# A change to a kernel

A Trainium2 kernel in Tile. Each change is traced through the code before it is run; then its result is given, and at the end why.

## The inputs

From the reference program:

~~~python
D_MODEL = 1024
BATCH = 1
SEQ = 256
DEPTH = 1
HEAD_DIM = 64
HEADS_DIFF = 4
HEADS_MOBA = 8
N_HEADS_TOTAL = HEADS_DIFF + HEADS_MOBA
DIFF_WIDTH = HEADS_DIFF * 2 * HEAD_DIM
MOBA_WIDTH = HEADS_MOBA * HEAD_DIM
MIX_WIDTH = DIFF_WIDTH + MOBA_WIDTH
IN_PROJ_WIDTH = 3 * MIX_WIDTH
DIFF_Q_BLOCK = 128
MOBA_BLOCK = 256
MOBA_TOPK = 3
MOBA_Q_CHUNK = 16
NUM_BUCKETS = 32
MAX_DISTANCE = 2048
N_GROUPS = 4
EXPERTS_PER_GROUP = 8
N_EXPERTS = N_GROUPS * EXPERTS_PER_GROUP
EXPERTS_PER_TOKEN = 2
EXPERT_HIDDEN = 256
DISPATCH_CHUNK = 256
RMS_EPS = 1e-6
NEG_INF = -1e30
kernel_name = 'hybrid_diffattn_moba_hier_moe'
_drawn_inputs = setup_inputs
def setup_inputs(seed: int = 0) -> dict:
    key = jax.random.key(seed)
    ks = jax.random.split(key, 20)
    f32 = jnp.float32
    def nrm(k, shape, scale):
        return jax.random.normal(k, shape, f32) * scale
    def gain(k, shape):
        return 1.0 + 0.05 * jax.random.normal(k, shape, f32)
    return {
        'x': nrm(ks[0], (BATCH, SEQ, D_MODEL), 1.0),
        'norm1_g': gain(ks[1], (DEPTH, D_MODEL)),
        'w_in': nrm(ks[2], (DEPTH, D_MODEL, IN_PROJ_WIDTH), D_MODEL ** -0.5),
        'diff_q_g': gain(ks[3], (DEPTH, HEAD_DIM)),
        'diff_k_g': gain(ks[4], (DEPTH, HEAD_DIM)),
        'lambda_q1': nrm(ks[5], (DEPTH, HEAD_DIM), 0.1),
        'lambda_k1': nrm(ks[6], (DEPTH, HEAD_DIM), 0.1),
        'lambda_q2': nrm(ks[7], (DEPTH, HEAD_DIM), 0.1),
        'lambda_k2': nrm(ks[8], (DEPTH, HEAD_DIM), 0.1),
        'diff_sub_g': gain(ks[9], (DEPTH, 2 * HEAD_DIM)),
        'moba_q_g': gain(ks[10], (DEPTH, HEAD_DIM)),
        'moba_k_g': gain(ks[11], (DEPTH, HEAD_DIM)),
        'rel_bias': nrm(ks[12], (NUM_BUCKETS, N_HEADS_TOTAL), 0.5),
        'w_out': nrm(ks[13], (DEPTH, MIX_WIDTH, D_MODEL), MIX_WIDTH ** -0.5),
        'norm2_g': gain(ks[14], (DEPTH, D_MODEL)),
        'router_group': nrm(ks[15], (DEPTH, D_MODEL, N_GROUPS), D_MODEL ** -0.5),
        'router_expert': nrm(ks[16], (DEPTH, N_GROUPS, D_MODEL, EXPERTS_PER_GROUP), D_MODEL ** -0.5),
        'w_gate': nrm(ks[17], (DEPTH, N_EXPERTS, D_MODEL, EXPERT_HIDDEN), D_MODEL ** -0.5),
        'w_up': nrm(ks[18], (DEPTH, N_EXPERTS, D_MODEL, EXPERT_HIDDEN), D_MODEL ** -0.5),
        'w_down': nrm(ks[19], (DEPTH, N_EXPERTS, EXPERT_HIDDEN, D_MODEL), EXPERT_HIDDEN ** -0.5),
    }
def setup_inputs(seed=0):
    import zlib
    import numpy as np
    out = dict(_drawn_inputs(seed))
    spreads = {}
    factors = {'lambda_q1': 8.0, 'moba_q_g': 3.675, 'moba_k_g': 3.434}
    for name, (base, spread) in spreads.items():
        noise = np.random.default_rng([zlib.crc32(name.encode()), seed]).standard_normal(out[name].shape)
        drawn = base * np.exp(spread * noise) if base else spread * noise
        out[name] = __import__('jax').numpy.asarray(drawn.astype(out[name].dtype))
    for name, factor in factors.items():
        out[name] = (out[name] * factor).astype(out[name].dtype)
    return out
~~~

## The kernel

This version passes the check below. Parts that the changes do not touch are left out, as marked.

~~~python
from contextlib import ExitStack
import numpy as np
import concourse.bass as bass
import concourse.tile as tile
from concourse import mybir
from concourse._compat import with_exitstack
F32 = mybir.dt.float32
F32R = mybir.dt.float32r
BF16 = mybir.dt.bfloat16
I32 = mybir.dt.int32
U32 = mybir.dt.uint32
AF = mybir.ActivationFunctionType
ALU = mybir.AluOpType
AX = mybir.AxisListType
PSUM = bass.MemoryType.PSUM
DRAM = bass.MemoryType.DRAM
P = 128
S = 256
D = 1024
NC = S // P
KC = D // P
HD = 64
E = 32
HID = 256
CAP = 32
EPS = 1e-6
LAMBDA_INIT = 0.8 - 0.6 * float(np.exp(-0.3 * 0))
RING = 16
SPLIT = 4
LATE, LATE2 = 4, 2
SLOTS = RING + LATE + LATE2
CUTS = (0,256,512,768,896,1024)
OVER_E = 28
ROWS_Q = 4
A_COLS = {}
_n = 0
for _name, _w in (("ident", P), ("g1", KC), ("gq", 2), ("gk", 2), ("sub", 1), ("g2", KC), ("g2p", KC),
                  ("iota", E), ("iota1", CAP), ("tri", P), ("router", KC * 40), ("lam", 4 * HD)):
    A_COLS[_name] = (_n, _n + _w)
    _n += _w
A_KEPT, A_LAM = A_COLS["tri"][0], A_COLS["lam"][0]
NB = 384
@with_exitstack
def hybrid_layer_kernel(ctx: ExitStack, tc: tile.TileContext, x, xt, w_in, w_out, w_gate, w_up, w_down, smalls, relb, out):
    nc = tc.nc
    ring = ctx.enter_context(tc.tile_pool(name="ring", bufs=RING))
    per = ctx.enter_context(tc.tile_pool(name="per", bufs=1))
    dram = ctx.enter_context(tc.tile_pool(name="dram", bufs=1, space=DRAM))
    sm = per.tile([P, A_KEPT], F32, name="sm")
    x2 = per.tile([P, NC, D], F32, name="x2")
    rstd = per.tile([P, NC], F32, name="rstd")
    neglam = per.tile([P, 1], F32, name="neglam")
    def col(name, i=None):
        a, b = A_COLS[name]
        return sm[:, a:b] if i is None else sm[:, a + i : a + i + 1]
    ident = col("ident")
    nc.scalar.preload_act_table_set("natural_log_exp_and_others")
    head = A_COLS["gq"][0]
    nc.sync.dma_start(sm[:, :head], smalls[:, :head])
    zeros = per.tile([P, P], BF16, name="zeros")
    nc.vector.memset(zeros, 0.0)
    def rows4(w, r0, c0):
        return w[r0 : r0 + 512, c0 : c0 + 512].rearrange("(k p) f -> p k f", p=P)
    units = []
    for c0 in (0, 512, 1024, 1536, 2048, 2560):
        for hf in range(2):
            units.append((rows4(w_in, hf * 512, c0), 4, 1))
    for grp in range(2):
        for nh in range(2):
            units.append((rows4(w_out, grp * 512, nh * 512), 4, 1))
    place = {e: [0, 0, 0] for e in range(E)}
    def expert_unit(e, i):
        src = (w_gate, w_up, w_down)[i][e]
        place[e][i] = len(units)
        if i < 2:
            units.append((src.rearrange("(p k) f -> p k f", p=P), KC, 1))
        else:
            units.append((src.rearrange("(k p) f -> p k f", p=P), 2, 1))
    for e in range(E):
        expert_unit(e, 0)
# ... lines 81 to 87 left out
    tiles = []
    early = {"units": 2}
    used = {"ring": [], "late": [], "late2": []}
    size = {"ring": RING, "late": LATE, "late2": LATE2}
    pools = {"ring": ring}
    LATE_AT = (30, 31, 32, 33)
    def home(j):
        if j >= 16 + SLOTS:
            return home(j - SLOTS)
        if j in LATE_AT:
            return "late"
        return "late2" if j >= 16 + RING + LATE else "ring"
    def fill(i, limit=len(units)):
        while len(tiles) < limit:
            j = len(tiles)
            h = home(j)
            if h not in pools:
                return
            cap = size[h] - (3 if h == "ring" and over_at - RING <= i < over_at else 0)
            if len(used[h]) >= cap and used[h][len(used[h]) - cap] >= i:
                return
            src, k, parts = units[j]
            t = pools[h].tile([P, 2048], F32, name=f"u{j}", tag=h)
            tv = t.rearrange("p (k f) -> p k f", k=k)
            for q in range(parts):
                if j == 0:
                    ks = slice(q * k // parts, (q + 1) * k // parts)
                    nc.sync.dma_start(tv[:, ks], src[:, ks])
                    xt_load(2, 4) if q == 0 else xt_load(4, 8)
                elif j < len(units) - 1:
                    nc.sync.dma_start(tv, src)
                else:
                    for a, b in zip(CUTS, CUTS[1:]):
                        nc.sync.dma_start(tv[:, :, a:b], src[:, :, a:b])
            tiles.append(t)
            used[h].append(j)
    def unit(i, low=None):
        fill(i if low is None else low, max(i + 1, early["units"]))
        return tiles[i]
    def rms_scale(ss, n, width, out_ap, pool):
        v = pool.tile([P, width], F32, name="rv", tag="rv", bufs=2)
        nc.vector.tensor_scalar(v, ss, 1.0 / n, EPS, op0=ALU.mult, op1=ALU.add)
        y0 = pool.tile([P, width], F32, name="ry", tag="ry", bufs=2)
        nc.scalar.activation(y0, v, AF.Ln)
        nc.scalar.activation(y0, y0, AF.Exp, scale=-0.5)
        t = pool.tile([P, width], F32, name="rt", tag="rt", bufs=2)
        nc.vector.tensor_tensor(t, y0, y0, op=ALU.mult)
        nc.vector.tensor_tensor(t, t, v, op=ALU.mult)
        nc.vector.tensor_scalar(t, t, -0.5, 1.5, op0=ALU.mult, op1=ALU.add)
        nc.vector.tensor_tensor(out_ap, y0, t, op=ALU.mult)
    def keep_warm(n, tag):
        if n:
            t = ps.tile([P, 512], F32, name="warm", tag=tag)
        for _ in range(n):
            nc.tensor.matmul(t, zeros, zeros.unsqueeze(1).broadcast_to([P, 4, P]), start=True, stop=True)
    mix = ExitStack()
    work = ExitStack()
    pm = work.enter_context(tc.tile_pool(name="pm", bufs=1, side="right"))
    ps = ctx.enter_context(tc.tile_pool(name="ps", bufs=2, space=PSUM))
    with ExitStack() as att:
        pq = att.enter_context(tc.tile_pool(name="pq", bufs=1))
        tiny = att.enter_context(tc.tile_pool(name="tiny", bufs=4))
        pa = att.enter_context(tc.tile_pool(name="pa", bufs=1))
        pw = att.enter_context(tc.tile_pool(name="pw", bufs=2))
        pd = att.enter_context(tc.tile_pool(name="pd", bufs=1))
        pb = att.enter_context(tc.tile_pool(name="pb", bufs=2))
        xhs = [p.tile([P, KC // 2, S], F32R, name="xh") for p in (pd, pm)]
        xls = [p.tile([P, KC // 2, S], F32R, name="xl") for p in (pd, pm)]
        qT = pq.tile([P, 4, S], F32, name="qT")
        kT = pq.tile([P, 4, S], F32, name="kT")
        rb = pb.tile([33, 12 + NB], F32, name="rb", tag="bias", bufs=3)
        rsb = pb.tile([12, NB], F32, name="rsb", tag="bias", bufs=3)
        rdr = dram.tile([12, NB], F32, name="rdr")
        gks = tiny.tile([P, 2], F32, name="gks", tag="gks", bufs=1)
        gsub = tiny.tile([P, 1], F32, name="gsub", tag="gsub", bufs=1)
        state = {}
        xts = [t.rearrange("p k t -> p (k t)") for t in (qT, kT)]
        def xt_load(a, b):
            half, j = divmod(a, KC // 2)
            nc.sync.dma_start(xts[half][:, j * S : (j + b - a) * S], xt[:, a * S : b * S])
        def x_split(k):
            half, j = divmod(k, KC // 2)
            src = xts[half][:, j * S : (j + 1) * S]
            h = xhs[half][:, j, :]
            nc.scalar.activation(h, src, AF.Copy, scale=col("g1", k))
            nc.vector.scalar_tensor_tensor(xls[half][:, j, :], src, col("g1", k), h.bitcast(F32),
                                           op0=ALU.mult, op1=ALU.subtract)
        def x_norm():
            for c in range(NC):
                sq = pa.tile([P, D], F32, name="sq", tag="vt")
                ss = tiny.tile([P, 1], F32, name="ss", tag="ss")
                nc.scalar.activation(sq, x2[:, c, :], AF.Square, accum_out=ss)
                rms_scale(ss, D, 1, rstd[:, c : c + 1], tiny)
        def scalars():
            lsc = tiny.tile([P, HD], F32, name="lsc", tag="lsc", bufs=1)
            ls = tiny.tile([P, 2], F32, name="ls", tag="ls", bufs=1)
            for i in range(2):
                a = i * 2 * HD
                nc.vector.tensor_tensor(lsc, lam[:, a : a + HD], lam[:, a + HD : a + 2 * HD], op=ALU.mult)
                nc.vector.tensor_reduce(ls[:, i : i + 1], lsc, axis=AX.X, op=ALU.add)
            nc.scalar.activation(ls, ls, AF.Exp)
            nc.vector.scalar_tensor_tensor(neglam, ls[:, 1:2], -LAMBDA_INIT, ls[:, 0:1], op0=ALU.add, op1=ALU.subtract)
            nc.vector.scalar_tensor_tensor(gks, col("gq"), HD**-0.5, col("gk"), op0=ALU.mult, op1=ALU.mult)
            nc.vector.tensor_scalar(gsub, col("sub"), 1.0 - LAMBDA_INIT, None, op0=ALU.mult)
        def bias_table():
            pb = ps.tile([P, 512], F32, name="pb", tag="tr")
            nc.tensor.matmul(pb[:12, :NB], rb[:, :12], rb[:, 12:], start=True, stop=True)
            nc.vector.tensor_copy(rsb, pb[:12, :NB])
            nc.sync.dma_start(rdr, rsb)
        def bias_loads():
            state["bias"] = [bias_tile(h0, nc.sync) for h0 in (0, 2, 4)]
        def bias_tile(h0, eng):
            t = pb.tile([P, 2, 256], F32, name="bias", tag="bias", bufs=3)
            src = bass.AP(tensor=rdr.tensor, offset=rdr.offset + h0 * NB, ap=[[1, P], [NB, 2], [1, 256]])
            eng.dma_start(t, src)
            return t
        def stage(u, k):
            raw = unit(u)[:, k * 512 : (k + 1) * 512]
            hi = pm.tile([P, 512], F32R, name="hi", tag="hi", bufs=SPLIT)
            lo = pm.tile([P, 512], F32R, name="lo", tag="lo", bufs=SPLIT)
            nc.scalar.activation(hi, raw, AF.Copy)
            (nc.gpsimd if u * 4 + k in (0,3,) else nc.vector).tensor_tensor(lo, raw, hi.bitcast(F32), op=ALU.subtract)
            return hi, lo
        def product_calls(hls, c, k0, first, last, pp, cols=slice(0, 512)):
            pp = pp[:, : cols.stop - cols.start]
            for kk, (hi, lo) in enumerate(hls):
                half, k = divmod(k0 + kk, KC // 2)
                ah = xhs[half][:, k, c * P : (c + 1) * P]
                al = xls[half][:, k, c * P : (c + 1) * P]
                for i, (a, w) in enumerate(((ah, hi), (al, hi), (ah, lo))):
                    yield lambda a=a, w=w, kk=kk, i=i: nc.tensor.matmul(
                        pp, a, w[:, cols], start=first and kk == 0 and i == 0, stop=last and kk == len(hls) - 1 and i == 2)
        def products(*args):
            for call in product_calls(*args):
                state["mm"] = call()
        def new_pp():
            return [ps.tile([P, 512], F32, name="pp", tag="pp") for _ in range(NC)]
        def post_qk(pps, g):
            ss = tiny.tile([P, NC, 8], F32, name="ssq", tag="ssq")
            raws = []
            for c in range(NC):
                raw = pb.tile([P, 8, HD], F32, name="qk", tag="qk", bufs=2)
# ... lines 230 to 234 left out
            for c in range(NC):
                sq = ps.tile([P, 512], F32, name="sq", tag="lg")
                nc.scalar.activation(sq, raws[c].rearrange("p h d -> p (h d)"), AF.Square)
                nc.vector.tensor_reduce(ss[:, c, :], sq.rearrange("p (h d) -> p h d", h=8), axis=AX.X, op=ALU.add)
            r = tiny.tile([P, NC, 8], F32, name="rq", tag="rq")
# ... lines 240 to 243 left out
        def heads_transposed(raws, dst, gscale):
            for c in range(NC):
                pt = ps.tile([P, 512], F32, name="pt", tag="tr")
                flat = raws[c].rearrange("p h d -> p (h d)")
                for j in range(4):
                    nc.tensor.transpose(pt[:, j * P : (j + 1) * P], flat[:, j * P : (j + 1) * P], ident)
                nc.scalar.activation(
                    dst[:, :, c * P : (c + 1) * P], pt.rearrange("p (j t) -> p j t", j=4), AF.Copy,
                    scale=1.0 if gscale is None else gscale)
        def post_v(pps):
            state["vt"] = dst = pa.tile([P, NC, 512], F32, name="vt", tag="vt")
            for c in range(NC):
                nc.scalar.activation(dst[:, c, :], pps[c], AF.Copy, scale=rstd[:, c : c + 1])
        def backward(ap):
            (ps_, pn), (_, n_) = ap.ap
            return bass.AP(tensor=ap.tensor, offset=ap.offset + n_ - 1, ap=[[ps_, pn], [-1, n_]])
        def step_a(g, hp):
            bt = state["bias"][hp // 2 if g == 0 else 2 + hp]
            lgs = [ps.tile([P, 512], F32, name="lg", tag="lg") for _ in range(2)]
            n = pw.tile([P, 2, 384], F32, name="n", tag="n", bufs=2)
# ... lines 264 to 270 left out
            for c in range(NC):
                nk = (c + 1) * P
                cs = slice(c * P, c * P + nk)
                mn = tiny.tile([P, 2], F32, name="mn", tag="mn")
                s = tiny.tile([P, 2], F32, name="s", tag="s")
# ... lines 276 to 281 left out
                rr = tiny.tile([P, 2], F32, name="rr", tag="rr")
# ... lines 283 to 286 left out
                else:
                    nc.vector.tensor_copy(state["rinv"][:, c, hp : hp + 1], rr[:, 0:1])
                    f = tiny.tile([P, 1], F32, name="f", tag="f")
                    nc.vector.scalar_tensor_tensor(f, s[:, 0:1], neglam, rr[:, 1:2], op0=ALU.mult, op1=ALU.mult)
                    nc.vector.scalar_tensor_tensor(n[:, 0, cs], n[:, 1, cs], f, n[:, 0, cs], op0=ALU.mult, op1=ALU.add)
        def step_b(g, hp):
            for m in range(1 if g == 0 else 2):
                pt = ps.tile([P, 512], F32, name="pt", tag="tr")
                for i in range(3):
                    nc.tensor.transpose(pt[:, i * P : (i + 1) * P], state[("n", g, hp)][:, m, i * P : (i + 1) * P], ident)
                w = pw.tile([P, 384], F32, name="wT", tag="wT", bufs=4)
                if m == 0:
                    nc.scalar.activation(w, pt[:, :384], AF.Copy)
                else:
                    nc.vector.tensor_copy(w, pt[:, :384])
                state[("wT", g, hp, m)] = w
        def step_c(g, hp):
# ... lines 304 to 310 left out
            at = ps.tile([P, 512], F32, name="at", tag="av")
# ... lines 312 to 321 left out
        def begin():
            state["av"] = [ps.tile([P, 512], F32, name="av", tag="av") for _ in range(NC)]
            state["rinv"] = tiny.tile([P, NC, 4], F32, name="rinv", tag="rinv")
        def finish():
            r = state["rinv"]
            r2 = tiny.tile([P, NC, 4], F32, name="r2", tag="r2")
            ss = tiny.tile([P, NC, 4], F32, name="ssa", tag="ssa")
            yt = pa.tile([P, NC, 512], F32, name="y", tag="vt")
# ... lines 330 to 336 left out
                nc.vector.tensor_reduce(ss[:, c, :], state["av"][c].rearrange("p (h d) -> p h d", h=4), axis=AX.X, op=ALU.add)
# ... lines 338 to 341 left out
        def transposed():
            for c in range(NC):
                flat = state["y"][c].rearrange("p h d -> p (h d)")
                pt = ps.tile([P, 512], F32, name="pt", tag="tr")
                for j in range(4):
                    nc.tensor.transpose(pt[:, j * P : (j + 1) * P], flat[:, j * P : (j + 1) * P], ident)
                pv = pt.rearrange("p (j t) -> p j t", j=4)
                h = xhs[0][:, :, c * P : (c + 1) * P]
                l = xls[0][:, :, c * P : (c + 1) * P]
                nc.scalar.activation(h, pv, AF.Copy, scale=gsub)
                nc.vector.scalar_tensor_tensor(l, pv, gsub, h.bitcast(F32), op0=ALU.mult, op1=ALU.subtract)
# ... lines 353 to 361 left out
        lam = pw.tile([P, 2, 384], F32, name="n", tag="n", bufs=2).rearrange("p m t -> p (m t)")[:, : 4 * HD]
        nc.sync.dma_start(lam, smalls[:, A_LAM : A_LAM + 4 * HD])
        def all_units():
            early["units"] = len(units)
        def attention(g, hp):
            return lambda: step_a(g, hp), lambda: step_b(g, hp), lambda: step_c(g, hp)
        (a0, b0, c0), (a1, b1, c1), (a2, b2, c2), (a3, b3, c3) = [attention(0, hp) for hp in range(4)]
        (d0, e0, f0), (d1, e1, f1), (d2, e2, f2), (d3, e3, f3) = [attention(1, hp) for hp in range(4)]
        def more_bias():
            state["bias"].append(bias_tile(2 * len(state["bias"]), nc.gpsimd))
# ... lines 372 to 379 left out
        def staged(i):
            for j in range(2 * i + SPLIT - 2, 2 * i + SPLIT):
                if j < 64:
                    ahead.append(stage(j // 4, j % 4))
            return [ahead.pop(0) for _ in range(2)]
# ... lines 385 to 410 left out
        for nh in range(2):
# ... lines 412 to 421 left out
    pools["late"] = ctx.enter_context(tc.tile_pool(name="late", bufs=LATE, reuse_waits="tile"))
    xq = ctx.enter_context(tc.tile_pool(name="xq", bufs=1, reuse_waits="tile"))
    x2q = xq.tile([P, NC, KC, P], F32, name="x2q")
    rt = ctx.enter_context(tc.tile_pool(name="rt", bufs=1, reuse_waits="tile"))
    ss2 = rt.tile([P, NC, 3], F32, name="ss2")
    xr = mix.enter_context(tc.tile_pool(name="xr", bufs=1, reuse_waits="tile"))
    tr = xr.tile([P, A_LAM - A_KEPT], F32, name="tr")
    nc.gpsimd.dma_start(tr, smalls[:, A_KEPT:A_LAM])
    tri = xr.tile([P, P], BF16, name="tri")
# ... lines 431 to 434 left out
    pls = [ps.tile([P, 512], F32, name="pl", tag="lg") for _ in range(NC)]
    sel = [{} for _ in range(NC)]
    def small(name, w, dt=F32, pool=None, tag=None, bufs=2):
        return (pool or rt).tile([P, w], dt, name=name, tag=tag or name, bufs=bufs)
    def added(c, n0, n, pp):
        for h in range(0, n, 256):
            dst = x2[:, c, n0 + h : n0 + h + 256]
            nc.vector.tensor_tensor(dst, dst, pp[:, h : h + 256], op=ALU.add)
            a = (n0 + h) // KC
            nc.gpsimd.tensor_copy(x2q[:, c, :, a : a + 256 // KC], dst.rearrange("t (p k) -> t k p", k=KC))
    def turned(c, n0, n, m):
        calls, xTs = [], []
        for h in range(n // m):
            pt = ps.tile([P, 512], F32, name="pt", tag="tr")[:, :m]
            src = x2[:, c, n0 + h * m : n0 + (h + 1) * m]
            dst = xr.tile([P, 2, P], F32, name="xT", tag="xT", bufs=3)
            def call(j, src=src, pt=pt, dst=dst, h=h):
                r = nc.tensor.transpose(pt[:, j * P : (j + 1) * P], src[:, j * P : (j + 1) * P], ident)
                if j == m // P - 1:
                    flat = dst.rearrange("p j t -> p (j t)")[:, :m]
                    if h == 1:
                        nc.vector.tensor_copy(flat, pt)
                    else:
                        nc.scalar.activation(flat, pt, AF.Copy)
                return r
# ... lines 460 to 463 left out
    def routed(c, n0, xTs):
        for j, (xT, i) in enumerate(xTs):
            k = n0 // P + j
            yield lambda k=k, xT=xT, i=i: nc.tensor.matmul(
                pls[c][:, :40], xT[:, i, :], rw[:, k, :], start=k == 0, stop=k == KC - 1)
    def squared(c, n0, n, pp, part):
        nc.scalar.activation(pp[:, :n], x2[:, c, n0 : n0 + n], AF.Square, accum_out=ss2[:, c, part : part + 1])
    def in_order(*calls):
        for call in calls:
            with tc.issue_after(state["mm"].ins):
                state["mm"] = call()
    def select(c):
        pl, d = pls[c], sel[c]
        gm, gi, pen = small("gm", 8), small("gi", 8, U32, xr), small("pen", 4, F32, xr)
        Lm, em, ei = small("Lm", E, F32, None, "t32", 3), small("em", 8), small("ei", 8, U32, xr)
        oh, mb = small("oh", 2 * E, BF16).rearrange("p (i e) -> p i e", i=2), small("mb", E, F32, None, "t32", 3)
        nc.vector.max(gm, pl[:, 32:40])
        nc.vector.max_index(gi, gm, pl[:, 32:40])
        nc.vector.tensor_tensor(pen, gi[:, 0:1].broadcast_to([P, 4]), col("iota")[:, 0:4], op=ALU.not_equal)
        nc.vector.scalar_tensor_tensor(
            Lm.rearrange("p (g e) -> p g e", g=4), pen.unsqueeze(2).broadcast_to([P, 4, 8]), -1.0e30,
            pl[:, 0:32].rearrange("p (g e) -> p g e", g=4), op0=ALU.mult, op1=ALU.add)
        nc.vector.max(em, Lm)
        nc.vector.max_index(ei, em, Lm)
        nc.vector.tensor_tensor(oh, ei[:, 0:2].unsqueeze(2).broadcast_to([P, 2, E]),
                                col("iota").unsqueeze(1).broadcast_to([P, 2, E]), op=ALU.is_equal)
        d["oh"] = oh
        prk = pl[:, 64 : 64 + E]
        in_order(*[lambda c2=c2, i=i: nc.tensor.matmul(
            prk, tri if c2 == c else ones, sel[c2]["oh"][:, i, :], start=c2 == 0 and i == 0, stop=c2 == c and i == 1)
            for c2 in range(c + 1) for i in range(2)])
        nc.vector.tensor_tensor(mb, oh[:, 0, :], oh[:, 1, :], op=ALU.add)
        nc.vector.scalar_tensor_tensor(R1[:, c, :], prk, 1.0, mb, op0=ALU.add, op1=ALU.mult)
        d.update(gm=gm, em=em)
    def token_scale(c):
        sst = small("sst", 1)
        nc.vector.tensor_tensor(sst, ss2[:, c, 0:1], ss2[:, c, 1:2], op=ALU.add)
        if c == 1:
            nc.vector.tensor_tensor(sst, sst, ss2[:, c, 2:3], op=ALU.add)
        rms_scale(sst, D, 1, rstd[:, c : c + 1], rt)
    def weights(c):
        r2, d = rstd[:, c : c + 1], sel[c]
        gm, em, oh = d["gm"], d["em"], d["oh"]
        ngm, gs, ge, ee, w1, w2 = (small(n, w, F32, ew) for n, w in (
            ("ngm", 2), ("gs", 1), ("ge", 4), ("ee", 1), ("w1", 1), ("w2", 1)))
        wa = small("wa", E, F32, None, "t32", 3)
        nc.vector.scalar_tensor_tensor(ngm[:, 0:1], gm[:, 0:1], -1.0, r2, op0=ALU.mult, op1=ALU.mult)
        nc.vector.scalar_tensor_tensor(ngm[:, 1:2], em[:, 0:1], -1.0, r2, op0=ALU.mult, op1=ALU.mult)
        nc.scalar.activation(ge, pls[c][:, 32:36], AF.Exp, bias=ngm[:, 0:1], scale=r2, accum_out=gs)
        nc.scalar.activation(ee, em[:, 1:2], AF.Exp, bias=ngm[:, 1:2], scale=r2)
        nc.vector.tensor_scalar(w1, ee, 1.0, gs, op0=ALU.add, op1=ALU.mult)
        nc.vector.reciprocal(w1, w1)
        nc.vector.tensor_tensor(w2, w1, ee, op=ALU.mult)
        nc.vector.tensor_scalar(wa, oh[:, 1, :], w2, None, op0=ALU.mult)
        nc.vector.scalar_tensor_tensor(W[:, c, :], oh[:, 0, :], w1, wa, op0=ALU.mult, op1=ALU.add)
    u = 16
    G = 4
    x2p = x2.rearrange("t c (p k) -> t c k p", k=KC)
    g2p = A_COLS["g2p"][0]
    def places(g, c):
        p = ew.tile([P, G, CAP], F32, name="Pm", tag="Pm", bufs=2)
        r = R1[:, c, g * G : (g + 1) * G].unsqueeze(2).broadcast_to([P, G, CAP])
        it = col("iota1").unsqueeze(1).broadcast_to([P, G, CAP])
        nc.vector.tensor_tensor(p, r, it, op=ALU.is_equal)
        ps_ = ew.tile([P, G * CAP], F32, name="Ps", tag="Ps", bufs=2)
        state["ps"] = nc.vector.tensor_scalar(ps_, p.rearrange("p g s -> p (g s)"), rstd[:, c : c + 1], None, op0=ALU.mult)
        return p, ps_
    def gathered(st, q4, pg, a, b):
        state["xe"] = nc.vector.tensor_tensor(
            st["xe"][:, q4 * 4 : q4 * 4 + 4, a:b], pg.rearrange("p (j t) -> p j t", j=4)[:, :, a:b],
            sm[:, g2p + q4 * 4 : g2p + q4 * 4 + 4].unsqueeze(2).broadcast_to([P, 4, b - a]), op=ALU.mult)
    def prep(g):
        st = {"g": g}
        st["P"] = [places(g, c) for c in range(NC)]
        st["xe"] = ew.tile([P, KC, G * CAP], F32, name="xe", tag="xe", bufs=1)
        for q4 in range(2):
            pg = ps.tile([P, 512], F32, name="pg", tag="tr")
            for j in range(4):
                for c in range(NC):
                    pe(nc.tensor.matmul(pg[:, j * P : (j + 1) * P], x2q[:, c, q4 * 4 + j, :], st["P"][c][1],
                                        start=c == 0, stop=c == NC - 1))
            gathered(st, q4, pg, 0, P)
        return st
    def weighted(st):
        g = st["g"]
        pt = ps.tile([P, 512], F32, name="ptr", tag="tr")
        for c in range(NC):
            q = st["P"][c][1].rearrange("p (g s) -> p g s", g=G)
            nc.vector.tensor_tensor(q, st["P"][c][0],
                                    W[:, c, g * G : (g + 1) * G].unsqueeze(2).broadcast_to([P, G, CAP]), op=ALU.mult)
            pe(nc.tensor.transpose(pt[:, c * P : (c + 1) * P], q.rearrange("p g s -> p (g s)"), ident))
        if g < E // G - 1:
            st["pT"] = ex.tile([P, S], F32, name="pT", tag="pT")
            st["o"] = ex.tile([P, D], F32, name="oG", tag="oG")
        else:
            t = pools["late"].tile([P, 2048], F32, name="oL", tag="late")
            st["o"], st["pT"] = t[:, :D], t[:, D : D + S]
        nc.scalar.activation(st["pT"], pt[:, :S], AF.Copy)
    def pe(call):
        state["mm"] = tc.keep_in_program_order(call)
    def half(e, st, i, low):
        j0 = (e % G) * CAP
        t = unit(place[e][i], low)
        wv = t.rearrange("p (k f) -> p k f", k=KC)
        pg = ps.tile([P, 512], F32, name="pgu", tag="pp")
        for r in range(KC // ROWS_Q):
            for q in range(ROWS_Q):
                k = q * (KC // ROWS_Q) + r
                pe(nc.tensor.matmul(pg[q * CAP : (q + 1) * CAP, :HID], st["xe"][:, k, j0 : j0 + CAP], wv[:, k, :],
                                    start=r == 0, stop=r == KC // ROWS_Q - 1, tile_position=(0, q * CAP)))
        return t, pg
    def gate(e, st):
        t, pg = half(e, st, 0, place[e - 1][0] if e else None)
        st["parts"] = t
        nc.scalar.activation(t[:, :HID], pg[:, :HID], AF.Copy)
        return t
    def up(e, st, t):
        _, pg = half(e, st, 1, place[e][0])
        nc.vector.tensor_copy(t[:, HID : 2 * HID], pg[:, :HID])
    def folded(t):
        pt = ps.tile([P, 512], F32, name="ptr", tag="tr")
        for j in range(4):
            pe(nc.tensor.transpose(pt[:, j * P : (j + 1) * P], t[:, j * P : (j + 1) * P], ident))
        parts = pt.rearrange("p (j q s) -> p j s q", j=4, q=ROWS_Q)
        gu = ew.tile([P, 4, CAP], F32, name="gu", tag="gu", bufs=1)
        nc.vector.tensor_reduce(gu[:, :2], parts[:, :2], axis=AX.X, op=ALU.add)
        nc.scalar.activation(gu[:, :2], gu[:, :2], AF.Silu)
        nc.vector.tensor_reduce(gu[:, 2:], parts[:, 2:], axis=AX.X, op=ALU.add)
        hT = ew.tile([P, 2, CAP], F32, name="hT", tag="hT", bufs=2)
        nc.vector.tensor_tensor(hT, gu[:, :2], gu[:, 2:], op=ALU.mult)
        return hT
    def warmed(n, tag):
        t = ps.tile([P, 512], F32, name="warm", tag=tag)
        for _ in range(n):
            pe(nc.tensor.matmul(t, zeros, zeros.unsqueeze(1).broadcast_to([P, 4, P]), start=True, stop=True))
    def down(e, st, hT, low):
        j0 = (e % G) * CAP
        dv = unit(place[e][2], low).rearrange("p (c n) -> p c n", c=2)
        pd = ps.tile([P, 512], F32, name="pd", tag="tr")
        for c in range(2):
            for j in range(4):
                pe(nc.tensor.matmul(pd[j * 32 : (j + 1) * 32, :256], hT[:, c, :], dv[:, c, j * 256 : (j + 1) * 256],
                                    start=c == 0, stop=c == 1, tile_position=(0, j * 32)))
        for j in range(4):
            dst = st["o"][j0 : j0 + CAP, j * 256 : (j + 1) * 256]
            if j % 2 == 0:
                nc.scalar.activation(dst, pd[j * 32 : (j + 1) * 32, :256], AF.Copy)
            else:
                nc.vector.tensor_copy(dst, pd[j * 32 : (j + 1) * 32, :256])
    y = []
    def combined(st, c, nh):
        pe(nc.tensor.matmul(y[c][nh], st["pT"][:, c * P : (c + 1) * P], st["o"][:, nh * 512 : (nh + 1) * 512],
                            start=st["g"] == 0, stop=st["g"] == E // G - 2))
        if st["g"] == E // G - 2:
            dst = x2[:, c, nh * 512 : (nh + 1) * 512]
            nc.vector.tensor_tensor(dst, dst, y[c][nh], op=ALU.add)
    def combine(st):
        if not y:
            y.extend([ps.tile([P, 512], F32, name="y", tag=t) for t in ("lg", "av")] for _ in range(NC))
        for c in range(NC):
            for nh in range(2):
                combined(st, c, nh)
    def last(e, st, hT):
        j0 = (e % G) * CAP
        dv = unit(place[e][2]).rearrange("p (c n) -> p c n", c=2)
        def first(j):
            pd = ps.tile([P, 512], F32, name="pd", tag="pp")
            a, b = CUTS[j], CUTS[j + 1]
            for c in range(2):
                pe(nc.tensor.matmul(pd[j0 : j0 + CAP, : b - a], hT[:, c, :], dv[:, c, a:b],
                                    start=c == 0, stop=c == 1, tile_position=(0, j0)))
            nc.scalar.activation(st["o"][j0 : j0 + CAP, a:b], pd[j0 : j0 + CAP, : b - a], AF.Copy)
        first(0)
        for j in range(len(CUTS) - 1):
            if j < len(CUTS) - 2:
                first(j + 1)
            cs = slice(CUTS[j], CUTS[j + 1])
            w = CUTS[j + 1] - CUTS[j]
            for c in range(NC):
                py = ps.tile([P, 512], F32, name="py", tag="lg" if c == 0 else "av")
                pe(nc.tensor.matmul(py[:, :w], st["pT"][:, c * P : (c + 1) * P], st["o"][:, cs], start=True, stop=True))
                nc.vector.tensor_tensor(x2[:, c, cs], x2[:, c, cs], py[:, :w], op=ALU.add)
            nc.sync.dma_start(out[:, cs].rearrange("(c p) n -> p c n", p=P), x2[:, :, cs])
    def overflow():
        rv = nc.values_load(flag[0:1, 0:1], min_val=0, max_val=S)
        used["ring"] += [over_at - 1] * 3
        with tc.If(rv > CAP):
            tA = ring.tile([P, 2048], F32, name="tA", tag="ring")
            tW = ring.tile([P, 2048], F32, name="tW", tag="ring")
            tH = ring.tile([P, 2048], F32, name="tH", tag="ring")
            xT = tA.rearrange("p (k t) -> p k t", k=KC)
            xn = tW.rearrange("p (c k t) -> p c k t", c=NC, k=KC)
            for c in range(NC):
                nc.scalar.activation(xn[:, c], x2p[:, c], AF.Copy, scale=rstd[:, c : c + 1])
                for q4 in range(2):
                    pt = ps.tile([P, 512], F32, name="ptr", tag="tr")
                    for j in range(4):
                        nc.tensor.transpose(pt[:, j * P : (j + 1) * P], xn[:, c, q4 * 4 + j, :], ident)
                    nc.vector.tensor_tensor(
                        xT[:, q4 * 4 : q4 * 4 + 4, c * P : (c + 1) * P], pt.rearrange("p (j t) -> p j t", j=4),
                        sm[:, g2p + q4 * 4 : g2p + q4 * 4 + 4].unsqueeze(2).broadcast_to([P, 4, P]), op=ALU.mult)
            hv = tH[:, 0:512].rearrange("p (c t) -> p c t", c=2)
            sv = tH[:, 512:1024].rearrange("p (c t) -> p c t", c=2)
            wo = tH[:, 1024 : 1024 + NC * E].rearrange("p (c e) -> p c e", c=NC)
            wc = tH[:, 1152 : 1152 + NC]
            for c in range(NC):
                nc.vector.scalar_tensor_tensor(wo[:, c, :], R1[:, c, :], CAP + 0.5, W[:, c, :], op0=ALU.is_gt, op1=ALU.mult)
            with tc.For_i(0, E, 1) as ie:
                for i, wsrc in enumerate((w_gate, w_up)):
                    nc.sync.dma_start(tW.rearrange("p (k f) -> p k f", k=KC),
                                      wsrc[bass.ds(ie, 1)].rearrange("a (p k) f -> p (a k) f", p=P))
                    wv = tW.rearrange("p (k f) -> p k f", k=KC)
                    for c in range(2):
                        ph = ps.tile([P, 512], F32, name="ph", tag="pp")
                        for k in range(KC):
                            nc.tensor.matmul(ph[:, :S], wv[:, k, c * P : (c + 1) * P], xT[:, k, :], start=k == 0, stop=k == KC - 1)
                        if i == 0:
                            nc.scalar.activation(sv[:, c, :], ph[:, :S], AF.Silu)
                        else:
                            nc.vector.tensor_tensor(hv[:, c, :], sv[:, c, :], ph[:, :S], op=ALU.mult)
                nc.sync.dma_start(tW.rearrange("p (c n) -> p c n", c=2),
                                  w_down[bass.ds(ie, 1)].rearrange("a (c p) n -> p (a c) n", p=P))
                wv = tW.rearrange("p (c n) -> p c n", c=2)
                for c in range(NC):
                    nc.vector.tensor_copy(wc[:, c : c + 1], wo[:, c, bass.ds(ie, 1)])
                    for nh in range(2):
                        py = ps.tile([P, 512], F32, name="py", tag="tr")
                        for kc in range(2):
                            nc.tensor.matmul(py, hv[:, kc, c * P : (c + 1) * P], wv[:, kc, nh * 512 : (nh + 1) * 512],
                                             start=kc == 0, stop=kc == 1)
                        dst = x2[:, c, nh * 512 : (nh + 1) * 512]
                        nc.vector.scalar_tensor_tensor(dst, py, wc[:, c : c + 1], dst, op0=ALU.mult, op1=ALU.add)
    st = {"g": 0, "P": []}
    for nh, c in ((0, 1), (0, 0), (1, 0)):
        if (nh, c) != (0, 0):
            hls = [h for b in range(2) for h in staged(28 + nh * 2 + b)]
        pp = ps.tile([P, 512], F32, name="pp", tag="pp")
# ... lines 701 to 709 left out
    ppa, ppb, *pgs = [ps.tile([P, 512], F32, name="pp", tag=t) for t in ("pp", "av", "av", "pp")]
# ... lines 711 to 719 left out
    ew = ctx.enter_context(tc.tile_pool(name="ew", bufs=2, side="right", reuse_waits="tile"))
    ones = ew.tile([P, P], BF16, name="ones", bufs=1)
    nc.gpsimd.memset(ones, 1.0)
    W = ew.tile([P, NC, E], F32, name="W", bufs=1)
    R1 = ew.tile([P, NC, E], F32, name="R1", bufs=1)
    flag = ew.tile([P, 1], I32, name="flag", bufs=1)
    pools["late2"] = ctx.enter_context(tc.tile_pool(name="late2", bufs=LATE2, side="right", reuse_waits="tile"))
# ... lines 727 to 735 left out
    for c in range(NC):
# ... lines 737 to 740 left out
        if c == 1:
            mix.close()
            ex = ctx.enter_context(tc.tile_pool(name="ex", bufs=1, reuse_waits="tile"))
            st["xe"] = ew.tile([P, KC, G * CAP], F32, name="xe", tag="xe", bufs=1)
        calls = [lambda k=k, c=c: nc.tensor.matmul(
            pgs[k // 4][:, k % 4 * P : k % 4 * P + P], x2q[:, c, k, :], st["P"][c][1],
            start=False, stop=c == 1 and k % 4 == 3) for k in range(KC)]
        if c == 0:
            in_order(*calls[:4])
            held = calls[4:]
        else:
            in_order(*held, *calls)
    for a, b in ((0, CAP), (CAP, G * CAP)):
        for q4 in range(2):
            gathered(st, q4, pgs[q4], a, b)
    t = gate(0, st)
    up(0, st, t)
    with tc.issue_after(state["ps"].ins):
        for c in range(NC):
            weights(c)
    pc = pls[1][:, 128 : 128 + E]
    for c in range(NC):
        for i in range(2):
            pe(nc.tensor.matmul(pc, ones, sel[c]["oh"][:, i, :], start=c == 0 and i == 0, stop=c == NC - 1 and i == 1))
    cm = small("cm", 1)
    with tc.issue_after(state["ps"].ins):
        nc.vector.tensor_reduce(cm, pc, axis=AX.X, op=ALU.max)
        nc.vector.tensor_copy(flag, cm)
    before, queue = None, []
    for e in range(1, E):
        g, i = divmod(e, G)
# ... lines 772 to 774 left out
        t = gate(e, st)
        queue.append((e - 1, old, folded(old_t)))
        if i == 2 and g > 0:
            combine(before)
        up(e, st, t)
        if i == G - 1 and g < E // G - 1:
            nxt = prep(g + 1)
        if i == 2:
            weighted(st)
        if e == E - 1:
            warmed(2, "lg")
        if e > 1:
            down(*queue.pop(0), place[e][0])
        if e == OVER_E:
            overflow()
    hT = folded(t)
    down(*queue.pop(0), place[E - 1][0])
    warmed(2, "lg")
    last(E - 1, st, hT)
_OUTS = [((1, 256, 1024), "float32")]
def _bucket_onehot():
    i = np.arange(NB)
    dist = i - 127
    n = np.maximum(dist, 0)
    nf = np.maximum(n, 1).astype(np.float64)
    large = 16 + (np.log(nf / 16) / np.log(2048 / 16) * 16 + 1e-9).astype(np.int64)
    b = np.where(n < 16, n, np.minimum(large, 31))
    oh = np.zeros((33, NB), np.float32)
    oh[b, i] = 1.0
    oh[:, dist < 0] = 0.0
    oh[32, dist < 0] = 1.0
    return oh
def _layout(inputs):
    a = {k: np.asarray(v) for k, v in inputs.items()}
    def pk(v):
        return v.reshape(KC, P).T
    def two(v):
        return np.concatenate([v, v])
    def rows(v):
        return np.broadcast_to(v[None, :], (P, v.shape[0]))
    idx = np.arange(P)
    parts = {
        "ident": np.eye(P, dtype=np.float32),
        "g1": pk(a["norm1_g"][0]),
        "gq": np.stack([two(a["diff_q_g"][0]), two(a["moba_q_g"][0])], 1),
        "gk": np.stack([two(a["diff_k_g"][0]), two(a["moba_k_g"][0])], 1),
        "sub": a["diff_sub_g"][0][:, None],
        "lam": rows(np.concatenate([a["lambda_q1"][0], a["lambda_k1"][0], a["lambda_q2"][0], a["lambda_k2"][0]])),
        "g2": pk(a["norm2_g"][0]),
        "g2p": a["norm2_g"][0].reshape(P, KC),
        "tri": (idx[:, None] < idx[None, :]).astype(np.float32),
        "iota": rows(np.arange(E, dtype=np.float32)),
        "iota1": rows(np.arange(1, CAP + 1, dtype=np.float32)),
        "router": np.concatenate(
            [a["router_expert"][0].transpose(1, 0, 2).reshape(D, E), a["router_group"][0], a["router_group"][0]], 1
        ).reshape(KC, P, 40).transpose(1, 0, 2).reshape(P, KC * 40),
    }
    smalls = np.concatenate([parts[n] for n in A_COLS], 1).astype(np.float32, copy=False)
    relb = np.concatenate(
        [np.concatenate([a["rel_bias"], np.full((1, 12), -1e30, np.float32)], 0), _bucket_onehot()], 1)
    return {
        "x": a["x"][0], "xt": a["x"][0].reshape(S, KC, P).transpose(2, 1, 0).reshape(P, KC * S), "w_in": a["w_in"][0], "w_out": a["w_out"][0], "w_gate": a["w_gate"][0],
        "w_up": a["w_up"][0], "w_down": a["w_down"][0], "smalls": smalls, "relb": relb,
    }
def kernel(**inputs):
    import concourse.bacc as _bacc
    from concourse.bass_utils import run_bass_kernel_spmd as _run
    nc = _bacc.Bacc("TRN2", target_bir_lowering=False, num_devices=1)
    arrays, args = {}, []
    for name, a in _layout(inputs).items():
        a = np.ascontiguousarray(a)
        arrays[f"in_{name}_dram"] = a
        args.append(nc.dram_tensor(f"in_{name}_dram", a.shape, mybir.dt.from_np(a.dtype), kind="ExternalInput").ap())
    outs = []
    for i, (shape, dtype) in enumerate(_OUTS):
        outs.append(nc.dram_tensor(f"out_{i}_dram", shape, mybir.dt.from_np(np.dtype(dtype)), kind="ExternalOutput").ap())
# ... lines 851 to 855 left out
~~~

## The check

Each version is built for the chip and then run in the instruction-level simulator with its race detector on. The run must end, and the outputs must be finite and agree with the reference within bounds. A version can fail by a data race, a semaphore race, a deadlock, NaN or inf, wrong values, a read of memory that it has not written, or a refusal by the build. The simulator fills memory that was never written with NaN and refuses most reads of bytes that still belong to an earlier tile. Tile gives a tile its slot at its first write; tiles of one tag take their slots in the order in which the code first writes them, while other ready work may be reordered; a deadlock over slots is found when the kernel is built. The race detector takes semaphore waits and drains, with what follows from them, as order. Queue order serves between TensorE's matmuls and transposes, except in the row-tile case below; on another engine it does not order a compute instruction's write after an earlier compute instruction's read, whatever the distance. It also counts as data races, when nothing orders them, two engines on one PSUM bank and 32-partition quadrant, reads included; two matmuls from different row tiles of one tiling mode into one bank and quadrant; and two Pool instructions in which different Q7 cores both read or both write the same 16 partitions, the cores being counted from each operand's start partition. A wait on an engine's compute instruction covers its earlier compute instructions. Most reads of SBUF or PSUM bytes last written under another tensor's name are refused, padding included.

## Change 1, to the kernel above

~~~diff
--- before.py
+++ after.py
@@ -29,7 +29,7 @@
 SPLIT = 4
 LATE, LATE2 = 4, 2
 SLOTS = RING + LATE + LATE2
-CUTS = (0,256,512,768,896,1024)
+CUTS = ((0, 0, 1024), (1, 0, 512), (1, 512, 1024))
 OVER_E = 28
 ROWS_Q = 4
 A_COLS = {}
@@ -117,8 +117,8 @@
                 elif j < len(units) - 1:
                     nc.sync.dma_start(tv, src)
                 else:
-                    for a, b in zip(CUTS, CUTS[1:]):
-                        nc.sync.dma_start(tv[:, :, a:b], src[:, :, a:b])
+                    for c, a, b in CUTS:
+                        nc.sync.dma_start(tv[:, c, a:b], src[:, c, a:b])
             tiles.append(t)
             used[h].append(j)
     def unit(i, low=None):
@@ -518,6 +518,7 @@
         nc.vector.scalar_tensor_tensor(W[:, c, :], oh[:, 0, :], w1, wa, op0=ALU.mult, op1=ALU.add)
     u = 16
     G = 4
+    CROSS = ((0, 0), (2, 0), (1, 1), (3, 1), (1, 0), (3, 0), (0, 1), (2, 1))
     x2p = x2.rearrange("t c (p k) -> t c k p", k=KC)
     g2p = A_COLS["g2p"][0]
     def places(g, c):
@@ -544,20 +545,30 @@
                                         start=c == 0, stop=c == NC - 1))
             gathered(st, q4, pg, 0, P)
         return st
+    def weighted_last(st):
+        t = pools["late"].tile([P, 2048], F32, name="oL", tag="late")
+        st["o"], st["pT"] = t[:, :D].rearrange("p (i n) -> p i n", i=G), t[:, D:].rearrange("p (i t) -> p i t", i=G)
+        for i in range(G):
+            pt = ps.tile([P, 512], F32, name="ptr", tag="tr")
+            for c in range(NC):
+                q = st["P"][c][1].rearrange("p (j s) -> p j s", j=G)
+                e = st["g"] * G + i
+                nc.vector.tensor_scalar(q, st["P"][c][0][:, i : i + 1, :].broadcast_to([P, G, CAP]),
+                                        W[:, c, e : e + 1], None, op0=ALU.mult)
+                pe(nc.tensor.transpose(pt[:, c * P : (c + 1) * P], q.rearrange("p j s -> p (j s)"), ident))
+            nc.scalar.activation(st["pT"][:, i, :], pt[:, :S], AF.Copy)
     def weighted(st):
         g = st["g"]
+        if g == E // G - 1:
+            return weighted_last(st)
         pt = ps.tile([P, 512], F32, name="ptr", tag="tr")
         for c in range(NC):
             q = st["P"][c][1].rearrange("p (g s) -> p g s", g=G)
             nc.vector.tensor_tensor(q, st["P"][c][0],
                                     W[:, c, g * G : (g + 1) * G].unsqueeze(2).broadcast_to([P, G, CAP]), op=ALU.mult)
             pe(nc.tensor.transpose(pt[:, c * P : (c + 1) * P], q.rearrange("p g s -> p (g s)"), ident))
-        if g < E // G - 1:
-            st["pT"] = ex.tile([P, S], F32, name="pT", tag="pT")
-            st["o"] = ex.tile([P, D], F32, name="oG", tag="oG")
-        else:
-            t = pools["late"].tile([P, 2048], F32, name="oL", tag="late")
-            st["o"], st["pT"] = t[:, :D], t[:, D : D + S]
+        st["pT"] = ex.tile([P, S], F32, name="pT", tag="pT")
+        st["o"] = ex.tile([P, D], F32, name="oG", tag="oG")
         nc.scalar.activation(st["pT"], pt[:, :S], AF.Copy)
     def pe(call):
         state["mm"] = tc.keep_in_program_order(call)
@@ -596,54 +607,63 @@
         t = ps.tile([P, 512], F32, name="warm", tag=tag)
         for _ in range(n):
             pe(nc.tensor.matmul(t, zeros, zeros.unsqueeze(1).broadcast_to([P, 4, P]), start=True, stop=True))
+    def down_product(hT, dv, pd, cs, js):
+        for c in cs:
+            for j in js:
+                pe(nc.tensor.matmul(pd[j * 32 : (j + 1) * 32, :256], hT[:, c, :], dv[:, c, j * 256 : (j + 1) * 256],
+                                    start=c == 0, stop=c == 1, tile_position=(0, j * 32)))
     def down(e, st, hT, low):
-        j0 = (e % G) * CAP
+        i = e % G
         dv = unit(place[e][2], low).rearrange("p (c n) -> p c n", c=2)
         pd = ps.tile([P, 512], F32, name="pd", tag="tr")
-        for c in range(2):
-            for j in range(4):
-                pe(nc.tensor.matmul(pd[j * 32 : (j + 1) * 32, :256], hT[:, c, :], dv[:, c, j * 256 : (j + 1) * 256],
-                                    start=c == 0, stop=c == 1, tile_position=(0, j * 32)))
+        down_product(hT, dv, pd, range(2), range(4))
+        if st["g"] == E // G - 1:
+            moved(st, i, pd, slice(0, P))
+            return
         for j in range(4):
-            dst = st["o"][j0 : j0 + CAP, j * 256 : (j + 1) * 256]
+            dst = st["o"][i * CAP : (i + 1) * CAP, j * 256 : (j + 1) * 256]
             if j % 2 == 0:
                 nc.scalar.activation(dst, pd[j * 32 : (j + 1) * 32, :256], AF.Copy)
             else:
                 nc.vector.tensor_copy(dst, pd[j * 32 : (j + 1) * 32, :256])
+    def moved(st, i, pd, rows):
+        nc.scalar.activation(st["o"][rows, i, :P], pd[rows, :P], AF.Copy)
+        nc.vector.tensor_copy(st["o"][rows, i, P:], pd[rows, P:256])
+    def spread(st, i, pairs):
+        for j, c in pairs:
+            r = slice(j * CAP, (j + 1) * CAP)
+            pe(nc.tensor.matmul(y[c][j // 2][:, j % 2 * 256 : j % 2 * 256 + 256], st["pT"][r, i, c * P : (c + 1) * P],
+                                st["o"][r, i, :], start=False, stop=i == G - 1, tile_position=(j * CAP, 0)))
     y = []
     def combined(st, c, nh):
         pe(nc.tensor.matmul(y[c][nh], st["pT"][:, c * P : (c + 1) * P], st["o"][:, nh * 512 : (nh + 1) * 512],
-                            start=st["g"] == 0, stop=st["g"] == E // G - 2))
-        if st["g"] == E // G - 2:
-            dst = x2[:, c, nh * 512 : (nh + 1) * 512]
-            nc.vector.tensor_tensor(dst, dst, y[c][nh], op=ALU.add)
+                            start=st["g"] == 0, stop=False))
     def combine(st):
         if not y:
             y.extend([ps.tile([P, 512], F32, name="y", tag=t) for t in ("lg", "av")] for _ in range(NC))
         for c in range(NC):
             for nh in range(2):
                 combined(st, c, nh)
+    def residual(c):
+        for nh in range(2):
+            pe(nc.tensor.matmul(y[c][nh], ident, x2[:, c, nh * 512 : (nh + 1) * 512], start=False, stop=False))
     def last(e, st, hT):
-        j0 = (e % G) * CAP
         dv = unit(place[e][2]).rearrange("p (c n) -> p c n", c=2)
-        def first(j):
-            pd = ps.tile([P, 512], F32, name="pd", tag="pp")
-            a, b = CUTS[j], CUTS[j + 1]
-            for c in range(2):
-                pe(nc.tensor.matmul(pd[j0 : j0 + CAP, : b - a], hT[:, c, :], dv[:, c, a:b],
-                                    start=c == 0, stop=c == 1, tile_position=(0, j0)))
-            nc.scalar.activation(st["o"][j0 : j0 + CAP, a:b], pd[j0 : j0 + CAP, : b - a], AF.Copy)
-        first(0)
-        for j in range(len(CUTS) - 1):
-            if j < len(CUTS) - 2:
-                first(j + 1)
-            cs = slice(CUTS[j], CUTS[j + 1])
-            w = CUTS[j + 1] - CUTS[j]
-            for c in range(NC):
-                py = ps.tile([P, 512], F32, name="py", tag="lg" if c == 0 else "av")
-                pe(nc.tensor.matmul(py[:, :w], st["pT"][:, c * P : (c + 1) * P], st["o"][:, cs], start=True, stop=True))
-                nc.vector.tensor_tensor(x2[:, c, cs], x2[:, c, cs], py[:, :w], op=ALU.add)
-            nc.sync.dma_start(out[:, cs].rearrange("(c p) n -> p c n", p=P), x2[:, :, cs])
+        pd = ps.tile([P, 512], F32, name="pd", tag="tr")
+        down_product(hT, dv, pd, (0,), range(4))
+        warmed(2, "pp")
+        for nh in range(2):
+            down_product(hT, dv, pd, (1,), (2 * nh, 2 * nh + 1))
+            moved(st, G - 1, pd, slice(nh * 64, nh * 64 + 64))
+            j = 2 * nh
+            spread(st, G - 1, ((j, 0), (j + 1, 1), (j + 1, 0), (j, 1)))
+            n = nh * 512
+            for h in range(2):
+                a, b = (256 * h, 256 * (1 - h))
+                nc.scalar.activation(x2[:, 0, n + a : n + a + 256], y[0][nh][:, a : a + 256], AF.Copy)
+                nc.vector.tensor_copy(x2[:, 1, n + b : n + b + 256], y[1][nh][:, b : b + 256])
+            nc.scalar.dma_start(out[:P, n : n + 512], x2[:, 0, n : n + 512])
+            nc.sync.dma_start(out[P:, n : n + 512], x2[:, 1, n : n + 512])
     def overflow():
         rv = nc.values_load(flag[0:1, 0:1], min_val=0, max_val=S)
         used["ring"] += [over_at - 1] * 3
@@ -782,14 +802,18 @@
         if i == 2:
             weighted(st)
         if e == E - 1:
-            warmed(2, "lg")
+            hT = folded(t)
         if e > 1:
             down(*queue.pop(0), place[e][0])
         if e == OVER_E:
             overflow()
-    hT = folded(t)
+        if e == E - 2:
+            residual(0)
+    residual(1)
+    spread(st, 0, CROSS)
+    spread(st, 1, CROSS)
     down(*queue.pop(0), place[E - 1][0])
-    warmed(2, "lg")
+    spread(st, 2, CROSS)
     last(E - 1, st, hT)
 _OUTS = [((1, 256, 1024), "float32")]
 def _bucket_onehot():
~~~

### Trace

1. The diff, in order:
- `CUTS` becomes (c, a, b) triples. The last unit's DMA writes `tv[:, c, a:b]`.
- `CROSS` lists (j, c) pairs.
- `weighted_last` takes one tag "late" tile, splits it into `o` [P,4,256] and `pT` [P,4,256], and uses four tag "tr" banks. `weighted` keeps only the earlier groups.
- `down_product` holds the old column-tiled loop. `down` calls `moved` for group 7.
- `spread` adds K=32 matmuls at `tile_position=(j * CAP, 0)` into the `y` banks.
- `combined` loses its stop and its add into x2. `residual` adds ident times x2 into `y`.
- `last` is rewritten: tag "tr" `pd`, warm matmuls on tag "pp", copies `y` to x2, and two output queues.
- In the main loop, `folded` for expert 31 moves up, the tag "lg" warm-ups go, and `residual` and `spread` calls come in.

2. DMA cuts. The last unit has k=2, so `tv` is [P,2,1024]. The triples cover c=0 columns 0 to 1024 and c=1 columns 0 to 512 and 512 to 1024. All 2048 columns are written. The only printed reader of the old tuple was the old `last`, now removed. Closed.

3. Does `weighted_last` fit and initialise its tile? `t[:, :D]` gives 1024 = 4·256 elements and `t[:, D:]` gives 4·256, together 2048. `q` takes expert i's places broadcast over j and scaled by W's column e=28+i. Transposed, row j*32+s holds slot s of expert i for each j. ACT writes pT[:, i, :] for i=0..3, all 256 tokens. The rewrite of `q` for i=1 follows the PE transpose for i=0, a tracked write after read. The four "tr" tiles rotate over two slots, each freed by its own Copy. Values agree.

4. `moved` and the layout of `o`. `down_product` writes output columns j*256.. to partitions j*32... `moved` copies columns 0:128 with ACT and 128:256 with DVE, same partitions. `spread` for j reads rows j*32..j*32+31 of both operands and writes `y[c][j // 2]` at columns (j%2)*256, hence output column j*256. Index correct. ACT and DVE both read one bank and quadrant of `pd`. Is that ordered? The framework's bank tracking serialises two engines within one PSUM tensor. Closed.

5. Order of first writes for group 7. At e=30, `weighted(st)` precedes `down`, which pops expert 28, so `o` and `pT` exist. At e=31 expert 29 is popped, and after the loop expert 30. `spread(st, 0)` and `spread(st, 1)` follow the downs of 28 and 29, `spread(st, 2)` follows 30, and `last` handles i=3. No unwritten read.

6. Early `folded(t)` at e=31. Three `hT` tiles exist: 29 and 30 in `queue`, and 31, with bufs=2. Can this lock? hT31's DVE multiply waits for hT29's readers, the matmuls of `down(29)`. Those come later in PE order than only the transposes of t31, which need a "tr" slot. The tr sequence is ptr30, ptr31, pd29. pd29 needs ptr30 freed by its two reductions, which depend on nothing later. PE then runs down(29), hT29 is freed and hT31 is written. gu has one buffer, freed by hT30's multiply, whose slot was hT28's, read at e=30. No cycle.

7. Life of `y`. It holds both "lg" and both "av" banks until the end. The old tag "lg" warm-ups and `py` tiles would have wanted those banks. Both are removed, and the new warm-up uses "pp". `overflow` uses "tr" and "pp". No slot wait on `y` arises in printed lines. Lines 772 to 774 are left out and stay undecided.

8. Accumulation in `y`. Group 0 starts each bank with 512 columns over 128 partitions, and all later writes use start=False, so bits are set everywhere. `residual(0)` comes after `overflow` at e=28, so x2 carries any overflow sum. The sum x2 plus groups 0..6 plus experts 28..31 is complete for both c.

9. Row tiles in `spread`. Each j names a different row tile with K=32 and all 128 output partitions. Do two different j meet in one bank? Run CROSS:
- (0,0): row 0, y[0][0], columns 0:256
- (2,0): row 64, y[0][1]
- (1,1): row 32, y[1][0]
- (3,1): row 96, y[1][1]
- (1,0): row 32, y[0][0], columns 256:512
- (3,0): row 96, y[0][1]
- (0,1): row 0, y[1][0]
- (2,1): row 64, y[1][1]
The first and fifth write y[0][0] in all four quadrants from rows 0 and 32. The same holds for the other three banks. Disjoint columns do not help, since the Trainium skill's PSUM page says different row tiles may not access one bank at the same time and that software must synchronise them.

10. Does anything order the first and fifth? `pe` fixes program order only, and the check's queue order excludes row tiles. The first waits on `moved` and `pT`, as does the fifth, for the same slices or sibling rows of the same two copies. No reader of y[0][0] stands between them, so no engine waits on the first and hands a semaphore back to PE. Three matmuls to other banks lie between, but distance is not a wait. The framework's bank tracking gives two TensorE instructions queue order only, and names row tiles as its exception. The suspicion stands.

11. Does `last` avoid it? For nh=0 the pairs are (0,0), (1,1), (1,0), (0,1). Rows 0 and 32 both write y[0][0], one matmul apart, again with no reader between. For nh=1, rows 64 and 96 meet in y[0][1]. The copies of `y` come only after all four. It recurs for every i.

12. Remaining places. In `last`, `pd` quadrants 0 and 1 are read before quadrants 2 and 3 get their second write; the two are disjoint by quadrant, and the framework's bank tracking serialises them within one PSUM tensor besides. The copies read y[0][nh] on ACT and y[1][nh] on DVE, different banks, into separate halves of x2. Each output DMA follows its copies through tracked dependencies. The x2 write after `residual`'s read is tracked too.

13. Weighing. Shapes, slots, values and first writes hold in the printed lines. The fault left is the pair of unordered matmuls from different row tiles in one bank and quadrant, present on every schedule from `spread(st, 0, CROSS)` onward. The forecast is a data race report, with some doubt only as to whether the builder adds a wait of its own.

Verdict before the run: it fails with a data race (chance of passing: 12 in 100).

### Result

The version failed with a data race.

~~~text
PsumBankConflict: PSUM bank conflict (core 0): PE WRITE(y_2049) and the earlier PE WRITE(y_2049) both use PSUM bank 7, partitions 0-31, and nothing orders them: the earlier instruction is PE instruction #1674 and engine PE is only synchronized with PE instructions through #1659. PSUM collision: two Tensor Engine matmuls from different row tiles (stationary operands at SBUF partitions 0 and 32, tiling mode 32x128) write the same PSUM bank quadrant (partitions 0-127 and 0-127) without ordering. The PE array runs different row tiles of one tiling mode concurrently; on trn2 this is NRT error 1004 (PSUM_COLLISION) at 4 or more fp32 columns per matmul and silently wrong sums at 1-2 columns.
Prior Instruction I-3705 :  PE Matmult out=[dt.float32@y_2049_set:[[512, 128], [1, 256]]] in=[dt.float32@oL_3612_set:[[2048, 32], [1, 256]], dt.float32@oL_3612_set+1024:[[2048, 32], [1, 128]]] start_tensor_calc=False stop_tensor_calc=False tile_size=(32, 128) tile_position=(0, 0) 
Current Instruction I-3709 :  PE Matmult out=[dt.float32@y_2049_set+256:[[512, 128], [1, 256]]] in=[dt.float32@oL_3612_set+65536:[[2048, 32], [1, 256]], dt.float32@oL_3612_set+66560:[[2048, 32], [1, 128]]] start_tensor_calc=False stop_tensor_calc=False tile_size=(32, 128) tile_position=(32, 0) 
~~~

## Trying a fix

Steps 9 and 10 found it. I-3705 at `tile_position=(0, 0)` and I-3709 at `(32, 0)` both write `y_2049`, bank 7, offsets 0 and 256; PE is synchronised only through #1659, before #1674. Each row tile needs its own bank, holding both token halves, in `last` too.

~~~diff
--- before.py
+++ after.py
@@ -633,19 +633,22 @@
         for j, c in pairs:
             r = slice(j * CAP, (j + 1) * CAP)
-            pe(nc.tensor.matmul(y[c][j // 2][:, j % 2 * 256 : j % 2 * 256 + 256], st["pT"][r, i, c * P : (c + 1) * P],
+            pe(nc.tensor.matmul(y[j][:, c * 256 : (c + 1) * 256], st["pT"][r, i, c * P : (c + 1) * P],
                                 st["o"][r, i, :], start=False, stop=i == G - 1, tile_position=(j * CAP, 0)))
     y = []
-    def combined(st, c, nh):
-        pe(nc.tensor.matmul(y[c][nh], st["pT"][:, c * P : (c + 1) * P], st["o"][:, nh * 512 : (nh + 1) * 512],
-                            start=st["g"] == 0, stop=False))
+    def combined(st, c, j):
+        pe(nc.tensor.matmul(y[j][:, c * 256 : (c + 1) * 256], st["pT"][:, c * P : (c + 1) * P],
+                            st["o"][:, j * 256 : (j + 1) * 256], start=False, stop=False))
     def combine(st):
         if not y:
-            y.extend([ps.tile([P, 512], F32, name="y", tag=t) for t in ("lg", "av")] for _ in range(NC))
+            y.extend(ps.tile([P, 512], F32, name="y", tag=t) for t in ("lg", "av", "lg", "av"))
+            for t in y:
+                pe(nc.tensor.matmul(t, zeros, zeros.unsqueeze(1).broadcast_to([P, 4, P]), start=True, stop=False))
         for c in range(NC):
-            for nh in range(2):
-                combined(st, c, nh)
+            for j in range(4):
+                combined(st, c, j)
     def residual(c):
-        for nh in range(2):
-            pe(nc.tensor.matmul(y[c][nh], ident, x2[:, c, nh * 512 : (nh + 1) * 512], start=False, stop=False))
+        for j in range(4):
+            pe(nc.tensor.matmul(y[j][:, c * 256 : (c + 1) * 256], ident, x2[:, c, j * 256 : (j + 1) * 256],
+                                start=False, stop=False))
     def last(e, st, hT):
         dv = unit(place[e][2]).rearrange("p (c n) -> p c n", c=2)
@@ -661,6 +664,6 @@
             for h in range(2):
                 a, b = (256 * h, 256 * (1 - h))
-                nc.scalar.activation(x2[:, 0, n + a : n + a + 256], y[0][nh][:, a : a + 256], AF.Copy)
-                nc.vector.tensor_copy(x2[:, 1, n + b : n + b + 256], y[1][nh][:, b : b + 256])
+                nc.scalar.activation(x2[:, 0, n + a : n + a + 256], y[j + h][:, :256], AF.Copy)
+                nc.vector.tensor_copy(x2[:, 1, n + b : n + b + 256], y[j + 1 - h][:, 256:])
             nc.scalar.dma_start(out[:P, n : n + 512], x2[:, 0, n : n + 512])
             nc.sync.dma_start(out[P:, n : n + 512], x2[:, 1, n : n + 512])
~~~

Bank j is now written by row tile j alone and by full-height matmuls, so no two row tiles of one mode meet. Four banks remain in use. The zero matmul sets all 512 columns' bits, so neither token half clears the other. ACT and DVE now swap banks between `h` passes, which Tile must serialise. The main doubt is a second fault in the new tail that the first report hid. Chance of passing: 84 in 100.

The patched version stopped with an error in the simulator.

~~~text
RuntimeError: I-3790: start=False matmul into y_2050 outside an open accumulation group in that PSUM bank (none started, already stopped, or the data belongs to another group): missing start=True?
~~~

### A second try, on top of the first

The bank conflict is gone; the patch fell short on the stop flags. I-3790 is a `start=False` matmul into `y_2050` that finds the bank's group already stopped. `y_2049` was the first `y` tile, so `y_2050` is likely `y[1]`. `spread` sets `stop=i == G - 1` on every pair. In `last` with j=0 the pairs run (0,0), (1,1), (1,0), (0,1): (1,1) stops bank 1, then (1,0) adds to it. Before the first patch each pair's stop covered another bank's half; with both token halves in one bank it comes one write early. Only the last write into a `y` bank may stop it. That is the third pair for bank j+1 and the fourth for bank j, for both `nh`. The `pgs` matmuls already stop once per bank, after four column blocks.

~~~diff
--- before.py
+++ after.py
@@ -631,8 +631,8 @@
         nc.vector.tensor_copy(st["o"][rows, i, P:], pd[rows, P:256])
     def spread(st, i, pairs):
-        for j, c in pairs:
+        for k, (j, c) in enumerate(pairs):
             r = slice(j * CAP, (j + 1) * CAP)
             pe(nc.tensor.matmul(y[j][:, c * 256 : (c + 1) * 256], st["pT"][r, i, c * P : (c + 1) * P],
-                                st["o"][r, i, :], start=False, stop=i == G - 1, tile_position=(j * CAP, 0)))
+                                st["o"][r, i, :], start=False, stop=i == G - 1 and k > 1, tile_position=(j * CAP, 0)))
     y = []
     def combined(st, c, j):
~~~

Each of the four banks is now opened once by its zero matmul and stopped once, on its final write; `CROSS` calls use i below 3 and never stop. The copies out come after all four pairs, so they read closed banks. The flags change no sum and no slot. The run had reached the final `spread`, which leaves only the tail's copies, output DMAs and the value comparison untested. Chance of passing: 90 in 100.

The patched version passed the check.

The pass bears out one bank per row tile and one stop per bank. The first patch was run alone and stopped at the error above; the stop condition was not run without it, and the patched version was not run on a chip. The first patch removes the row-tile conflict. The second changes only stop flags, which have no measured effect on trn2, so it satisfies the simulator and changes nothing that a chip would compute. Together they add four zero matmuls and split each `combined` and `residual` matmul in two. "Before the first patch each pair's stop covered another bank's half" is false: (0, 0) and (1, 0) shared `y[0][0]`. "Leaves only" also omits the `nh` = 1 matmuls and `moved`.

## Why change 1 failed

The deciding rule is in the first message and in the Trainium skill's PSUM page: different row tiles of one tiling mode may not write one bank and quadrant unordered. Before the change, the `combined` and `py` matmuls used all 128 rows, and the printed ones with a `tile_position` were column tiles, so no two row tiles met in them.

The second fault was in the change too. In this kernel the simulator takes a `start=False` matmul only into a group still open in its bank, so only the final write may stop it. In the failing version's `last`, (0, 0) would stop `y[0][0]` and (1, 0) would then write it; the race report ended the run first. Before the change, `combined` wrote each bank once per group, with the stop at group 6. The same page measured no effect of the stop flag on hardware, so this second rule is the simulator's.

The first fault is real on trn2 hardware too: the page measured error 1004 at 4 or more fp32 columns, and each matmul here has 256. The failing version itself was not run on a chip.

The trace in hindsight. The forecast before the run was right, and steps 9 and 10 decided it. Step 11 correctly finds the same pattern in `last`; no run shows that pair.

Step 1 is false in "uses four tag "tr" banks": four tiles share two banks, as step 3 says. Step 2 is false in "The only printed reader of the old tuple was the old `last`": `zip(CUTS, CUTS[1:])` in `fill` read it too, and the change replaces it. Neither touches the finding.

Step 13 is false in "The fault left is the pair of unordered matmuls": the early stop in the last `spread` calls was a second one. Step 8 followed the start flags but not the stops.

Step 7 left lines 772 to 774 open; the patched version passed with them as they stand. The first result settles step 13's doubt: the builder added no ordering wait for this pair.

To carry over. When matmuls are placed in different row tiles of one tiling mode, list the PSUM bank and quadrants of each row tile's output. If two row tiles share a bank and quadrant with no semaphore wait or drain that orders them, disjoint columns and program order do not make it safe. For the simulator, list the writes of each accumulation group in order as well, and let only the last one carry the stop.
